# Order of the wide and narrow matmuls, and of their start and stop flags, in the paired-weight projections of the PE stream (`pairs`)

A Trainium2 kernel in raw Bass, reviewed for correctness before it was run.

## The reference

~~~python
import jax
import jax.numpy as jnp
from jax import lax
import numpy as np
D_MODEL = 1024
BATCH = 1
SEQ = 256
DEPTH = 1
D_MIX = 2 * D_MODEL
EPS = 1e-6
NEG_INF = -1e30
ATT_WIDTH = D_MIX // 4
ATT_HEAD_DIM = 64
ATT_HEADS = ATT_WIDTH // ATT_HEAD_DIM
MOBA_BLOCK = 256
MOBA_TOPK = 3
MOBA_Q_CHUNK = 32
SSM_WIDTH = D_MIX // 2
SSM_HEAD_DIM = 64
SSM_HEADS = SSM_WIDTH // SSM_HEAD_DIM
SSM_GROUPS = 2
SSM_STATE = 128
SSM_CONV = 4
SSM_CHUNK = 128
SSM_CONV_DIM = SSM_WIDTH + 2 * SSM_GROUPS * SSM_STATE
MLSTM_WIDTH = D_MIX // 4
MLSTM_HEAD_DIM = 128
MLSTM_HEADS = MLSTM_WIDTH // MLSTM_HEAD_DIM
MLSTM_CONV = 4
MLSTM_CHUNK = 128
FFN_HIDDEN = 11 * D_MODEL // 4
FFN_CONV = 3
PROJ_SIZES = (ATT_WIDTH, ATT_WIDTH, ATT_WIDTH,
              SSM_WIDTH, SSM_CONV_DIM, SSM_HEADS,
              2 * MLSTM_WIDTH, MLSTM_WIDTH, MLSTM_WIDTH,
              MLSTM_HEADS, MLSTM_HEADS)
P_IN = sum(PROJ_SIZES)
kernel_name = "hybrid_moba_ssd_mlstm_convglu"
def rmsnorm(x, w):
    xf = x.astype(jnp.float32)
    y = xf * lax.rsqrt(jnp.mean(xf * xf, axis=-1, keepdims=True) + EPS)
    return (y * w.astype(jnp.float32)).astype(x.dtype)
def causal_dwconv(x, w, b):
    k_width, chans = w.shape
    y = lax.conv_general_dilated(x, w[:, None, :].astype(x.dtype), window_strides=(1,),
                                 padding=[(k_width - 1, 0)],
                                 dimension_numbers=('NWC', 'WIO', 'NWC'),
                                 feature_group_count=chans)
    return y + b.astype(x.dtype)
def split_columns(t, sizes):
    offs = np.cumsum(np.array(sizes))[:-1]
    return jnp.split(t, [int(o) for o in offs], axis=-1)
def moba_attention(q, k, v):
    bsz, seq, heads, dh = q.shape
    n_blocks = -(-seq // MOBA_BLOCK)
    n_gate = max(n_blocks, MOBA_TOPK)
    pad = n_blocks * MOBA_BLOCK - seq
    q = q.transpose(0, 2, 1, 3)
    k = jnp.pad(k.transpose(0, 2, 1, 3), ((0, 0), (0, 0), (0, pad), (0, 0)))
    v = jnp.pad(v.transpose(0, 2, 1, 3), ((0, 0), (0, 0), (0, pad), (0, 0)))
    k_blocks = k.reshape(bsz, heads, n_blocks, MOBA_BLOCK, dh)
    v_blocks = v.reshape(bsz, heads, n_blocks, MOBA_BLOCK, dh)
    k_mean = jnp.mean(k_blocks.astype(jnp.float32), axis=3)
    k_mean = jnp.pad(k_mean, ((0, 0), (0, 0), (0, n_gate - n_blocks), (0, 0)))
    n_chunks = seq // MOBA_Q_CHUNK
    q_chunks = jnp.moveaxis(q.reshape(bsz, heads, n_chunks, MOBA_Q_CHUNK, dh), 2, 0)
    b_idx = jnp.arange(bsz)[:, None, None, None]
    h_idx = jnp.arange(heads)[None, :, None, None]
    slot = jnp.arange(MOBA_TOPK + 1)
    is_routed = slot < MOBA_TOPK
    key_off = jnp.arange(MOBA_BLOCK)
    block_ids = jnp.arange(n_gate)
    scale = dh ** -0.5
    def attend_chunk(args):
        qc, c = args
        start = c * MOBA_Q_CHUNK
        own = start // MOBA_BLOCK
        q_pos = start + jnp.arange(MOBA_Q_CHUNK)
        gate = jnp.einsum('bhqd,bhnd->bhqn', qc.astype(jnp.float32), k_mean)
        gate = jnp.where(block_ids < own, gate, NEG_INF)
        _, top_idx = lax.top_k(gate, MOBA_TOPK)
        top_idx = jnp.minimum(top_idx, n_blocks - 1)
        own_idx = jnp.full(top_idx.shape[:-1] + (1,), own, dtype=top_idx.dtype)
        sel = jnp.concatenate([top_idx, own_idx], axis=-1)
        k_sel = k_blocks[b_idx, h_idx, sel]
        v_sel = v_blocks[b_idx, h_idx, sel]
        s = jnp.einsum('bhqd,bhqrkd->bhqrk', qc, k_sel,
                       preferred_element_type=jnp.float32) * scale
        causal = (own * MOBA_BLOCK + key_off)[None, :] <= q_pos[:, None]
        valid = jnp.where(is_routed[None, :, None], (slot < own)[None, :, None],
                          causal[:, None, :])
        p = jax.nn.softmax(jnp.where(valid, s, NEG_INF), axis=(-2, -1))
        return jnp.einsum('bhqrk,bhqrkd->bhqd', p.astype(v_sel.dtype), v_sel)
    out = lax.map(attend_chunk, (q_chunks, jnp.arange(n_chunks)))
    return out.transpose(1, 0, 3, 2, 4).reshape(bsz, seq, heads * dh)
def mamba2_ssd(z, xbc, dt_raw, conv_w, conv_b, dt_bias, a_log, d_skip, norm_w):
    bsz, seq, _ = z.shape
    hpg = SSM_HEADS // SSM_GROUPS
    n_chunks = seq // SSM_CHUNK
    xbc = jax.nn.silu(causal_dwconv(xbc, conv_w, conv_b)).astype(jnp.float32)
    xs, b_in, c_in = jnp.split(xbc, [SSM_WIDTH, SSM_WIDTH + SSM_GROUPS * SSM_STATE], axis=-1)
    xs = xs.reshape(bsz, n_chunks, SSM_CHUNK, SSM_GROUPS, hpg, SSM_HEAD_DIM)
    b_in = b_in.reshape(bsz, n_chunks, SSM_CHUNK, SSM_GROUPS, SSM_STATE)
    c_in = c_in.reshape(bsz, n_chunks, SSM_CHUNK, SSM_GROUPS, SSM_STATE)
    dt = jax.nn.softplus(dt_raw.astype(jnp.float32) + dt_bias.astype(jnp.float32))
    dt = dt.reshape(bsz, n_chunks, SSM_CHUNK, SSM_GROUPS, hpg)
    a = -jnp.exp(a_log.astype(jnp.float32)).reshape(SSM_GROUPS, hpg)
    log_decay = jnp.cumsum(dt * a, axis=2)
    x_dt = xs * dt[..., None]
    causal = jnp.tril(jnp.ones((SSM_CHUNK, SSM_CHUNK), dtype=bool))[:, :, None, None]
    seg = log_decay[:, :, :, None] - log_decay[:, :, None, :]
    decay = jnp.exp(jnp.where(causal, seg, -jnp.inf))
    cb = jnp.einsum('bclgn,bcsgn->bclsg', c_in, b_in)
    y = jnp.einsum('bclsg,bclsge,bcsgep->bclgep', cb, decay, x_dt)
    to_end = jnp.exp(log_decay[:, :, -1:] - log_decay)
    chunk_states = jnp.einsum('bclgn,bclge,bclgep->bcgepn', b_in, to_end, x_dt)
    chunk_decay = jnp.exp(log_decay[:, :, -1])
    def carry_state(state, inp):
        s_chunk, d_chunk = inp
        return state * d_chunk[..., None, None] + s_chunk, state
    init = jnp.zeros((bsz, SSM_GROUPS, hpg, SSM_HEAD_DIM, SSM_STATE), jnp.float32)
    _, start = lax.scan(carry_state, init,
                        (jnp.moveaxis(chunk_states, 1, 0), jnp.moveaxis(chunk_decay, 1, 0)))
    start = jnp.moveaxis(start, 0, 1)
    y = y + jnp.einsum('bclgn,bcgepn,bclge->bclgep', c_in, start, jnp.exp(log_decay))
    y = y + xs * d_skip.astype(jnp.float32).reshape(SSM_GROUPS, hpg)[:, :, None]
    y = y.reshape(bsz, seq, SSM_WIDTH) * jax.nn.silu(z.astype(jnp.float32))
    y = rmsnorm(y.reshape(bsz, seq, SSM_GROUPS, SSM_WIDTH // SSM_GROUPS),
                norm_w.reshape(SSM_GROUPS, SSM_WIDTH // SSM_GROUPS))
    return y.reshape(bsz, seq, SSM_WIDTH).astype(z.dtype)
def mlstm_chunkwise(qk_pre, v, o_pre, i_pre, f_pre, conv_w, conv_b, i_bias, f_bias, norm_w):
    out_dtype = o_pre.dtype
    bsz, seq, _ = v.shape
    n_chunks = seq // MLSTM_CHUNK
    shp = (bsz, n_chunks, MLSTM_CHUNK, MLSTM_HEADS, MLSTM_HEAD_DIM)
    gshp = shp[:-1]
    qk = jax.nn.silu(causal_dwconv(qk_pre, conv_w, conv_b)).astype(jnp.float32)
    q, k = jnp.split(qk, 2, axis=-1)
    q = q.reshape(shp)
    k = k.reshape(shp) * (MLSTM_HEAD_DIM ** -0.5)
    v = v.astype(jnp.float32).reshape(shp)
    log_i = (i_pre.astype(jnp.float32) + i_bias.astype(jnp.float32)).reshape(gshp)
    log_f = jax.nn.log_sigmoid(f_pre.astype(jnp.float32) + f_bias.astype(jnp.float32)).reshape(gshp)
    cum_f = jnp.cumsum(log_f, axis=2)
    tot_f = cum_f[:, :, -1]
    a = tot_f[:, :, None] - cum_f + log_i
    m_loc = jnp.max(a, axis=2)
    w_loc = jnp.exp(a - m_loc[:, :, None])
    c_loc = jnp.einsum('bclh,bclhd,bclhe->bchde', w_loc, v, k)
    n_loc = jnp.einsum('bclh,bclhe->bche', w_loc, k)
    def carry_state(carry, inp):
        c_st, n_st, m_st = carry
        cl, nl, ml, gc = inp
        m_new = jnp.maximum(gc + m_st, ml)
        s_old = jnp.exp(gc + m_st - m_new)
        s_new = jnp.exp(ml - m_new)
        new = (c_st * s_old[..., None, None] + cl * s_new[..., None, None],
               n_st * s_old[..., None] + nl * s_new[..., None],
               m_new)
        return new, carry
    init = (jnp.zeros((bsz, MLSTM_HEADS, MLSTM_HEAD_DIM, MLSTM_HEAD_DIM), jnp.float32),
            jnp.zeros((bsz, MLSTM_HEADS, MLSTM_HEAD_DIM), jnp.float32),
            jnp.zeros((bsz, MLSTM_HEADS), jnp.float32))
    _, (c_start, n_start, m_start) = lax.scan(
        carry_state, init,
        (jnp.moveaxis(c_loc, 1, 0), jnp.moveaxis(n_loc, 1, 0),
         jnp.moveaxis(m_loc, 1, 0), jnp.moveaxis(tot_f, 1, 0)))
    c_start = jnp.moveaxis(c_start, 0, 1)
    n_start = jnp.moveaxis(n_start, 0, 1)
    m_start = jnp.moveaxis(m_start, 0, 1)
    causal = jnp.tril(jnp.ones((MLSTM_CHUNK, MLSTM_CHUNK), dtype=bool))[:, :, None]
    d = cum_f[:, :, :, None] - cum_f[:, :, None, :] + log_i[:, :, None, :]
    d = jnp.where(causal, d, -jnp.inf)
    inter = cum_f + m_start[:, :, None]
    m_row = jnp.maximum(jnp.max(d, axis=3), inter)
    w_intra = jnp.exp(d - m_row[:, :, :, None])
    w_inter = jnp.exp(inter - m_row)
    scores = jnp.einsum('bcthd,bcshd->bctsh', q, k) * w_intra
    num = (jnp.einsum('bctsh,bcshd->bcthd', scores, v)
           + w_inter[..., None] * jnp.einsum('bchde,bcthe->bcthd', c_start, q))
    den = jnp.sum(scores, axis=3) + w_inter * jnp.einsum('bche,bcthe->bcth', n_start, q)
    h = num / jnp.maximum(jnp.abs(den), jnp.exp(-m_row))[..., None]
    h = rmsnorm(h, norm_w.reshape(MLSTM_HEADS, MLSTM_HEAD_DIM))
    h = jax.nn.sigmoid(o_pre.astype(jnp.float32)).reshape(shp) * h
    return h.reshape(bsz, seq, MLSTM_WIDTH).astype(out_dtype)
def conv_glu(h, w_up, conv_w, conv_b, w_down):
    gate, val = jnp.split(jnp.einsum('bsd,df->bsf', h, w_up), 2, axis=-1)
    gate = causal_dwconv(gate, conv_w, conv_b)
    return jnp.einsum('bsf,fd->bsd', jax.nn.gelu(gate, approximate=False) * val, w_down)
def setup_inputs(seed: int = 0) -> dict:
    key = jax.random.key(seed)
    ks = jax.random.split(key, 24)
    f32 = jnp.float32
    def nrm(k, shape, scale):
        return jax.random.normal(k, shape, f32) * scale
    def gain(k, shape):
        return 1.0 + 0.02 * jax.random.normal(k, shape, f32)
    dt0 = jnp.exp(jax.random.uniform(ks[7], (DEPTH, SSM_HEADS), f32,
                                     minval=float(np.log(1e-3)), maxval=float(np.log(1e-1))))
    return {
        "x": jax.random.normal(ks[0], (BATCH, SEQ, D_MODEL), f32),
        "norm1_w": gain(ks[1], (DEPTH, D_MODEL)),
        "w_in": nrm(ks[2], (DEPTH, D_MODEL, P_IN), D_MODEL ** -0.5),
        "q_norm_w": gain(ks[3], (DEPTH, ATT_HEAD_DIM)),
        "k_norm_w": gain(ks[4], (DEPTH, ATT_HEAD_DIM)),
        "ssm_conv_w": nrm(ks[5], (DEPTH, SSM_CONV, SSM_CONV_DIM), SSM_CONV ** -0.5),
        "ssm_conv_b": nrm(ks[6], (DEPTH, SSM_CONV_DIM), 0.02),
        "ssm_dt_bias": dt0 + jnp.log(-jnp.expm1(-dt0)),
        "ssm_a_log": jnp.log(jax.random.uniform(ks[8], (DEPTH, SSM_HEADS), f32, minval=1.0, maxval=16.0)),
        "ssm_d": gain(ks[9], (DEPTH, SSM_HEADS)),
        "ssm_norm_w": gain(ks[10], (DEPTH, SSM_WIDTH)),
        "mlstm_conv_w": nrm(ks[11], (DEPTH, MLSTM_CONV, 2 * MLSTM_WIDTH), MLSTM_CONV ** -0.5),
        "mlstm_conv_b": nrm(ks[12], (DEPTH, 2 * MLSTM_WIDTH), 0.02),
        "mlstm_i_bias": nrm(ks[13], (DEPTH, MLSTM_HEADS), 0.1),
        "mlstm_f_bias": jnp.linspace(3.0, 6.0, MLSTM_HEADS, dtype=f32)[None, :]
                        + nrm(ks[14], (DEPTH, MLSTM_HEADS), 0.02),
        "mlstm_norm_w": gain(ks[15], (DEPTH, MLSTM_WIDTH)),
        "w_out": nrm(ks[16], (DEPTH, D_MIX, D_MODEL), D_MIX ** -0.5),
        "norm2_w": gain(ks[17], (DEPTH, D_MODEL)),
        "ffn_w_up": nrm(ks[18], (DEPTH, D_MODEL, 2 * FFN_HIDDEN), D_MODEL ** -0.5),
        "ffn_conv_w": nrm(ks[19], (DEPTH, FFN_CONV, FFN_HIDDEN), FFN_CONV ** -0.5),
        "ffn_conv_b": nrm(ks[20], (DEPTH, FFN_HIDDEN), 0.02),
        "ffn_w_down": nrm(ks[21], (DEPTH, FFN_HIDDEN, D_MODEL), FFN_HIDDEN ** -0.5),
    }
def reference(x, norm1_w, w_in, q_norm_w, k_norm_w, ssm_conv_w, ssm_conv_b, ssm_dt_bias,
              ssm_a_log, ssm_d, ssm_norm_w, mlstm_conv_w, mlstm_conv_b, mlstm_i_bias,
              mlstm_f_bias, mlstm_norm_w, w_out, norm2_w, ffn_w_up, ffn_conv_w, ffn_conv_b,
              ffn_w_down):
    bsz, seq, _ = x.shape
    for l in range(DEPTH):
        h = rmsnorm(x, norm1_w[l])
        proj = jnp.einsum('bsd,dp->bsp', h, w_in[l])
        (aq, ak, av, z, xbc, dt_raw, m_qk, m_v, m_o, m_i, m_f) = split_columns(proj, PROJ_SIZES)
        head_shape = (bsz, seq, ATT_HEADS, ATT_HEAD_DIM)
        aq = rmsnorm(aq.reshape(head_shape), q_norm_w[l])
        ak = rmsnorm(ak.reshape(head_shape), k_norm_w[l])
        y_att = moba_attention(aq, ak, av.reshape(head_shape))
        y_ssm = mamba2_ssd(z, xbc, dt_raw, ssm_conv_w[l], ssm_conv_b[l], ssm_dt_bias[l],
                           ssm_a_log[l], ssm_d[l], ssm_norm_w[l])
        y_mlstm = mlstm_chunkwise(m_qk, m_v, m_o, m_i, m_f, mlstm_conv_w[l], mlstm_conv_b[l],
                                  mlstm_i_bias[l], mlstm_f_bias[l], mlstm_norm_w[l])
        mix = jnp.concatenate([y_att, y_ssm, y_mlstm], axis=-1)
        x = x + jnp.einsum('bsm,md->bsd', mix, w_out[l])
        h = rmsnorm(x, norm2_w[l])
        x = x + conv_glu(h, ffn_w_up[l], ffn_conv_w[l], ffn_conv_b[l], ffn_w_down[l])
    return x
_drawn_inputs = setup_inputs
def setup_inputs(seed=0):
    import zlib
    import numpy as np
    out = dict(_drawn_inputs(seed))
    spreads = {}
    factors = {'q_norm_w': 8.0,
     'k_norm_w': 8.0,
     'ssm_conv_b': 2.985,
     'ssm_d': 5.652,
     'ssm_norm_w': 4.766,
     'mlstm_conv_b': 8.0,
     'mlstm_i_bias': 8.0,
     'mlstm_norm_w': 8.0,
     'norm2_w': 4.333,
     'ffn_conv_b': 6.151}
    for name, (base, spread) in spreads.items():
        noise = np.random.default_rng([zlib.crc32(name.encode()), seed]).standard_normal(out[name].shape)
        drawn = base * np.exp(spread * noise) if base else spread * noise
        out[name] = jnp.asarray(drawn.astype(out[name].dtype))
    for name, factor in factors.items():
        out[name] = (out[name] * factor).astype(out[name].dtype)
    return out
~~~

## The kernel before

This version passed the check below.

Parts that the change does not touch are left out, as marked.

~~~python
from contextlib import ExitStack
import concourse.bass as bass
from concourse import mybir
F32 = mybir.dt.float32
F32R = mybir.dt.float32r
ACT = mybir.ActivationFunctionType
ALU = mybir.AluOpType
AX = mybir.AxisListType
P = 128
EPS = 1e-6
NEG = -1e30
def columns(D, SH):
    AW, SW = D // 2, D
    MW = D // 2
    o_z = 3 * AW
    o_xbc = o_z + SW
    o_dt = o_xbc + SW + 4 * P
    o_mqk = o_dt + SH
    o_mv = o_mqk + 2 * MW
    o_mo = o_mv + MW
    o_if = o_mo + MW
    GC = 512
    groups = [o_xbc, o_xbc + GC, o_xbc + 2 * GC, o_mqk, o_mqk + GC, o_mv, 0, AW, o_mo, 2 * AW, o_z, o_z + GC]
    return groups, o_dt, o_if
OUT_PAIRS = [0, 12, 14, 2, 4, 6, 8, 10]
def build(nc, A, out):
    _, T, D = A["x"].shape
    NT = T // P
    KD = D // P
    AW, DH = D // 2, 64
    AH = AW // DH
    SW = D
    SH, NG = SW // 64, 2
    MW = D // 2
    MH = MW // P
    FH = A["w_down"].shape[0] * 2
    FC = FH // P
    FJ = FC // 2
    GC = 512
    SCALE_A = DH ** -0.5
    SCALE_M = float(P) ** -0.5
    VA = 132
    assert (T, D, SH, AH, MH) == (256, 1024, 16, 8, 4) and FC % 2 == 0 and FJ % 2 == 1
    GROUPS, _, _ = columns(D, SH)
    NCONV = 5
    G_MV, G_AQ, G_AK, G_MO, G_AV, G_Z = 5, 6, 7, 8, 9, 10
    U_Z = 2 * G_Z
    U_OUT = 2 * len(GROUPS)
    U_FFN = U_OUT + len(OUT_PAIRS)
    SPLIT = (512, 400)
    POOL_UNITS = (5, 6, 7, 8, 9, 10, 12, U_FFN + 1)
    NR = 3
    with ExitStack() as ctx:
        def sb(name, shape, dt=F32):
            return ctx.enter_context(nc.sbuf_tensor(name, shape, dt))
        def sem(name):
            return ctx.enter_context(nc.semaphore(name))
# ... lines 58 to 112 left out
        EL = xw_b[:, 0:1024].rearrange("p (c l) -> p c l", c=KD)
# ... lines 114 to 132 left out
        pj = [ctx.enter_context(nc.psum_tensor(f"pj{i}", [P, 1024], F32)) for i in range(2)]
        mx = [ctx.enter_context(nc.psum_tensor(f"mx{i}", [P, 1024], F32)) for i in range(2)]
# ... lines 135 to 144 left out
        C_DT, C_LD, C_DTE = (0, 16), (32, 48), 80
        C_G, C_ENM, C_WI = (96, 100), (104, 108), 112
# ... lines 147 to 166 left out
        ld_rows = nc.dram_tensor("ld_rows", [1, SH * T], F32)
        m_rows_d = nc.dram_tensor("m_rows_d", [1, MH * T], F32)
# ... lines 169 to 177 left out
        def step_unit(i, c):
            return i * 3 + (U_FFN + 2 + c)
        def step_slot(c):
            return (U_FFN + 2 + c) % NR
        def landed(u):
# ... lines 183 to 185 left out
        def up_count(i, h):
            return U_FFN + h + 1 if isinstance(i, int) and i == 0 else i * 3 + (U_FFN + h)
        def part_of(ps, part):
            return ps.rearrange("p (j x) -> p j x", j=2)[:, :, part * T:(part + 1) * T]
        def score_home(h):
# ... lines 191 to 195 left out
        def high(h, part):
            return part_of(pj[h][:, :], part)
        def conv_home(u):
            return {3: mx[1], 4: mx[0], 5: pj[0], 7: mx[1], 9: pj[0]}.get(u, pj[1])
        def conv_block(g, b, i):
# ... lines 201 to 205 left out
        TAIL = [(0, 0, 512), (0, 512, 512), (1, 0, 512), (1, 512, 256), (1, 768, 256)]
# ... lines 207 to 229 left out
        def _(sp):
# ... lines 231 to 258 left out
            for u in range(1, U_OUT):
                slot_free(u)
                sp.dma_start(wraw[:, u % NR, :], in_unit(u)).then_inc(wdma[u % NR], 16)
                if u == 1:
                    sp.dma_start(par[:, :], A["par"][:, :]).then_inc(s.par_in, 16)
                for job, args in rows_jobs.get(u, []):
                    job(*args)
            for i in range(len(OUT_PAIRS)):
                slot_free(U_OUT + i)
                sp.dma_start(wraw[:, (U_OUT + i) % NR, :], out_unit(i)).then_inc(wdma[(U_OUT + i) % NR], 16)
            def load_up(u, slot, j, half):
                slot_free(u)
# ... lines 271 to 291 left out
        NCONST = 10
        @block.gpsimd
        def _(pool):
# ... lines 295 to 313 left out
            pool.wait_ge(s.w0_in0, 16)
            pool.tensor_copy(whi[:, 0, 0:512], wraw[:, 0, 0:512]).then_inc(s.w0_first, 1)
            pool.wait_ge(s.w24_hi, 1)
            pool.wait_ge(s.w0_lo, 4)
# ... lines 318 to 345 left out
        def _(act):
            def split(u, slot=None, count=None):
                if slot is None:
                    slot, count = u % NR, landed(u)
                act.wait_ge(wdma[slot], count)
                if not isinstance(u, int) or u >= NR:
                    act.wait_ge(s.unit_done, u - NR + 1)
                nc.scalar.copy(whi[:, slot, :], wraw[:, slot, :]).then_inc(s.hi_done, 1)
            def row_norm(ready, ssq, ms, rt, col, between=None):
                for t in range(NT):
                    if t and between:
# ... lines 357 to 362 left out
                    nc.scalar.activation(r, r, ACT.Sqrt).then_inc(rt, 1)
            def transposed_hi(ps_sem, hi_sem, dst, pcol, banks, only=None):
                for b in range(banks) if only is None else [only]:
                    act.wait_ge(ps_sem, b + 1)
# ... lines 367 to 370 left out
            def group_computed(g):
                act.wait_ge(s.unit_done, 2 * g + 2)
            def conv_params(g, b, i, tap):
                c = (g - 3 if g >= 3 else g) * 4 + 2 * b + i
                return (p_mcw + 8 * tap + c, p_mcb + c) if g >= 3 else (p_scw + 12 * tap + c, p_scb + c)
            def conv_low(u):
                act.wait_ge(s.unit_done, u + 1)
                if u >= 4:
                    act.wait_ge(s.conv_sum, u - 3)
                nc.scalar.copy(conv_half(u), part_of(conv_home(u), 1)).then_inc(s.conv_low, 1)
            def conv_base(g, b):
                if g:
# ... lines 383 to 444 left out
            def mv_copy():
                group_computed(G_MV)
                nc.scalar.copy(vaug[:, :, :, 0:P],
                               pj[G_MV % 2][:, :].rearrange("p (c h d) -> p c h d", c=NT, h=MH)).then_inc(s.mv_ready, 1)
            def cst_copy():
                act.wait_ge(s.cst_ps, 1)
# ... lines 451 to 454 left out
            def qk_square(g):
                group_computed(g)
                nc.scalar.activation(qk_rows[:, g - G_AQ, :], pj[g % 2][:, :], ACT.Square).then_inc(s.qk_sq, 1)
            def qk_root(i):
                act.wait_ge(s.qk_ms, i + 1)
# ... lines 460 to 465 left out
            def av_copy():
                group_computed(G_AV)
                nc.scalar.copy(v_att, pj[G_AV % 2][:, :].rearrange("p (c n) -> p c n", c=NT)).then_inc(s.av_ready, 1)
            def mo_evac():
                group_computed(G_MO)
                nc.scalar.activation(so, pj[G_MO % 2][:, :].rearrange("p (c n) -> p c n", c=NT), ACT.Sigmoid).then_inc(s.mo_ready, 1)
            def z_table():
                nc.scalar.preload_act_table(ACT.Silu)
            def exp_table():
                nc.scalar.preload_act_table(ACT.Exp)
            def z_low(i):
                act.wait_ge(s.unit_done, U_Z + i + 1)
                nc.scalar.copy(szT[:, 2 * i:2 * i + 2, :], high(i % 2, 1)).then_inc(s.z_low, 1)
            def z_silu(g):
# ... lines 480 to 598 left out
            def piece_hi(u, k):
# ... lines 600 to 603 left out
                cs = slice(k * 512, (k + 1) * 512)
                nc.scalar.copy(whi[:, u, cs], wraw[:, u, cs]).then_inc((s.w0_hi, s.w1_hi)[u], 1)
            def h_hi(c):
                act.wait_ge(s.hT_ps, c + 1 if c < 4 else KD)
# ... lines 608 to 663 left out
            def low_copy(i, h):
                act.wait_ge(s.unit_done, up_count(i, h))
                nc.scalar.copy(low[:, h, :, :], high(h, 1)).then_inc(s.low_copied, 1)
            def gate_base(i, b):
# ... lines 668 to 672 left out
            def last_gate(i, b):
                for k in range(2):
# ... lines 675 to 685 left out
                    nc.scalar.copy(gT_hi[:, b, k, :], glu[:, k, :]).then_inc(s.ghi, 1)
            def gate_act(i, first=False):
                act.wait_ge(s.gconv, i + 1)
                if not first:
                    act.wait_ge(s.glo, i)
                nc.scalar.activation(glu, acc[:, 0, :, :], ACT.Gelu).then_inc(s.gact, 1)
            def gate_hi(i, b):
                act.wait_ge(s.gprod, i + 1)
                nc.scalar.copy(gT_hi[:, b, :, :], glu).then_inc(s.ghi, 1)
            def step(i, b, first=False, last=False):
                low_copy(i, 1)
                if not first:
# ... lines 698 to 713 left out
        def _(dve):
# ... lines 715 to 723 left out
            def heads(ap, k):
                return ap.unsqueeze(2).to_broadcast([P, ap.shape[1], k])
            def split(u, slot=None):
                if isinstance(u, int) and u in POOL_UNITS:
                    return
# ... lines 729 to 731 left out
                nc.vector.tensor_tensor(wlo[:, slot, :], wraw[:, slot, :], whi[:, slot, :].bitcast(F32),
                                        ALU.subtract).then_inc(s.lo_done, 1)
            def row_norm(ssq, ms, rt, rows, col, before=None):
                for t in range(NT):
                    if before:
# ... lines 737 to 741 left out
                    link(nc.vector.reciprocal(r, r))
                    nc.vector.tensor_scalar(xn[:, t, :], x_sb[:, t, :], r, None, ALU.mult).then_inc(rows, 1)
            def transposed_lo(hi_sem, lo_sem, dst_hi, dst_lo, pcol, banks, only=None):
                for b in range(banks) if only is None else [only]:
                    dve.wait_ge(hi_sem, 2 * b + 2)
# ... lines 747 to 751 left out
            def rows_softplus():
# ... lines 753 to 756 left out
                link(nc.vector.scalar_tensor_tensor(out=r_u[:, 0, :], in0=bank[0][0:16, 0:T], scalar=bias3[0:16, 0:1], in1=rows_low[0:16, :],
                                                    op0=ALU.add, op1=ALU.add))
                nc.vector.tensor_scalar(r_u[0:8, 1, :], r_u[0:8, 1, :], bias3[0:8, 1:2], None, ALU.subtract).then_inc(s.rows_gates, 1)
                dve.wait_ge(s.rows_gates, 1)
                nc.vector.scalar_tensor_tensor(out=r_e, in0=r_u, scalar=-1.0, in1=r_u, op0=ALU.mult, op1=ALU.max).then_inc(s.rows_abs, 1)
                dve.wait_ge(s.rows_e, 1)
                nc.vector.tensor_scalar(r_v, r_e, 1.0, None, ALU.add).then_inc(s.rows_v, 1)
                dve.wait_ge(s.rows_v, 1)
                link(nc.vector.scalar_tensor_tensor(out=r_e, in0=r_v, scalar=1.0, in1=r_e, op0=ALU.subtract, op1=ALU.subtract))
# ... lines 766 to 782 left out
            def cols_copy():
# ... lines 784 to 786 left out
                def both(at, n):
                    return cols[:, at:at + 2 * n].rearrange("p (c x) -> p c x", c=2)
                nc.vector.tensor_scalar(both(C_LD[0], 16), two(32, 16), -1.0, None, ALU.mult).then_inc(s.cols_ready, 1)
                nc.vector.tensor_copy(both(C_DT[0], 16), two(0, 16)).then_inc(s.cols_ready, 1)
                nc.vector.tensor_copy(cols[:, C_DTE:C_DTE + 16], bank[0][:, 2 * P:2 * P + 16]).then_inc(s.cols_ready, 1)
# ... lines 792 to 813 left out
            def xs_evac(c, half):
# ... lines 815 to 822 left out
                d = C_DT[c] + 8 * half
                nc.vector.tensor_tensor(of(xdt[:, c, cs]), ps, heads(cols[:, d:d + 8], 64), ALU.mult).then_inc(s.xs_done, 1)
            def skip(g):
                dve.wait_ge(s.conv_act, 2 * g + 2)
# ... lines 827 to 903 left out
            def p_mask(h):
# ... lines 905 to 912 left out
                link(nc.vector.tensor_reduce(sums[:, h, 1:2], p[:, P:384], AX.X, ALU.max))
                nc.vector.tensor_scalar(sums[:, h, 2:4], sums[:, h, 0:2], -SCALE_A, None, ALU.mult).then_inc(s.p_masked, 1)
            def p_scale(h):
                dve.wait_ge(s.p_exp, 2 * h + 2)
                link(nc.vector.reciprocal(sums[:, h, 6:8], sums[:, h, 4:6]))
                for t, (a, b) in enumerate(((0, P), (P, 384))):
                    p = pr[h][:, a:b]
                    nc.vector.tensor_scalar(p, p, sums[:, h, 6 + t:7 + t], None, ALU.mult).then_inc(s.p_scaled, 1)
            def att_lo(r):
                dve.wait_ge(s.att_hi, r + 1)
# ... lines 923 to 949 left out
            def add_att():
                dve.wait_ge(s.unit_done, U_OUT + 4)
                for t in range(NT):
                    nc.vector.tensor_tensor(x_sb[:, t, :], x_sb[:, t, :], pj[t][:, :], ALU.add).then_inc(s.x2_att, 1)
            def add_ssm():
                dve.wait_ge(s.unit_done, U_OUT + 6)
                dve.wait_ge(s.yg_r, 1)
                for t in range(NT):
# ... lines 958 to 1071 left out
            dve.wait_ge(s.root_inv, 1)
            nc.vector.tensor_scalar(rdiag[:, 0, :], ident[:, :], stat[:, 2:3], None, ALU.mult).then_inc(s.diag0, 1)
            inverse_root(1)
            piece_lo(0, 0)
            h_lo(0)
            nc.vector.tensor_scalar(xn[:, 1, right], x_sb[:, 1, right], stat[:, 3:4], None, ALU.mult).then_inc(s.xn_second, 1)
            for k in (1, 2, 3):
                piece_lo(0, k)
# ... lines 1080 to 1091 left out
            def add_mix(half, t):
                if half and t:
                    dve.wait_ge(s.unit_done, U_FFN)
                else:
                    dve.wait_ge(s.x2_ps, 2 * half + t + 1)
                cs = slice(half * 512, (half + 1) * 512)
                dve.wait_ge(s.x2_g0, t + 1)
                nc.vector.scalar_tensor_tensor(out=x_sb[:, t, cs], in0=pj[t][:, cs], scalar=stat[:, 21 + 2 * t:22 + 2 * t],
                                               in1=x_sb[:, t, cs], op0=ALU.mult, op1=ALU.add).then_inc(s.x2_ready, 1)
            def x2_lo(half):
# ... lines 1102 to 1109 left out
            def x2_root():
# ... lines 1111 to 1113 left out
                for t in range(NT):
                    nc.vector.tensor_scalar(rdiag[:, t, :], ident[:, :], stat[:, 38 + t:39 + t], None, ALU.mult).then_inc(s.rdiag_ready, 1)
            add_mix(0, 0)
            add_mix(0, 1)
# ... lines 1118 to 1125 left out
            def halves_sum(i, h):
                dve.wait_ge(s.low_copied, i * 2 + (h + 1))
                if not (isinstance(i, int) and i == 0):
                    dve.wait_ge(s.gprod, i)
                nc.vector.tensor_tensor(gv[:, h, :, :], low[:, h, :, :], high(h, 0), ALU.add).then_inc(s.summed, 1)
# ... lines 1131 to 1152 left out
            def gate_lo(i, b):
                dve.wait_ge(s.ghi, i + 1)
                nc.vector.tensor_tensor(gT_lo[:, b, :, :], glu, gT_hi[:, b, :, :].bitcast(F32), ALU.subtract).then_inc(s.glo, 1)
            def step(i, b, first=False, last=False):
                halves_sum(i, 1)
                gate_scale(i, b)
                if not first:
                    split(step_unit(i, 1), step_slot(1))
                gate_taps(i, b)
                if first:
                    split(step_unit(i, 2), step_slot(2))
                gate_mul(i, b)
                if not first:
                    split(step_unit(i, 2), step_slot(2))
                gate_lo(i, b)
                halves_sum(i + 1, 0)
                if not last:
                    split(step_unit(i + 1, 0), step_slot(0))
            split(step_unit(0, 0))
            halves_sum(0, 0)
# ... lines 1173 to 1190 left out
                nc.vector.tensor_tensor(glu[:, k, :], glu[:, k, :], gv[:, k, 1, :], ALU.mult).then_inc(s.gprod, 1)
                dve.wait_ge(s.ghi, i + 1 + k)
                nc.vector.tensor_tensor(gT_lo[:, b, k, :], glu[:, k, :], gT_hi[:, b, k, :].bitcast(F32), ALU.subtract).then_inc(s.glo, 1)
            def add_out(src, k):
                t, at, n = TAIL[k]
                rows = x_sb[:, t, at:at + n]
                return nc.vector.scalar_tensor_tensor(out=rows, in0=src, scalar=stat[:, 38 + t:39 + t], in1=rows, op0=ALU.mult, op1=ALU.add)
            dve.wait_ge(s.unit_done, U_FFN + 3 * FJ - 1)
            nc.vector.scalar_tensor_tensor(out=x_sb[:, 1, 512:1024], in0=mx[1][:, 512:1024], scalar=stat[:, 39:40], in1=x_sb[:, 1, 512:1024],
                                           op0=ALU.mult, op1=ALU.add).then_inc(s.tail_added, 1)
            for k in range(5):
                dve.wait_ge(s.last_ps, k + 1)
                if k >= 3:
                    dve.wait_ge(s.tail_added, 1)
                add_out(tail_home(k), k).then_inc(s.res_ready, 1)
        @block.tensor
        def _(pe):
            def products(ps, a_hi, a_lo, b_hi, b_lo, start, stop, shared=False):
                pe_mm = nc.tensor.matmul
                pe_mm(ps, a_hi, b_hi, start=start, stop=False, skip_group_check=shared)
                pe_mm(ps, a_hi, b_lo, start=False, stop=False, skip_group_check=shared)
                return pe_mm(ps, a_lo, b_hi, start=False, stop=stop, skip_group_check=shared)
            def channels_first(ps, slot, half, turned=None, pieces=None, between=None):
                for k in range(4):
                    kk = half * 4 + k
                    if k == 1 and between:
                        between()
                    if turned:
                        pe.wait_ge(turned, kk + 1)
                    if pieces:
                        pe.wait_ge(pieces, k + 1)
                    for c in range(4):
                        w = slice(k * 512 + c * P, k * 512 + (c + 1) * P)
                        ins = products(ps[:, c * T:(c + 1) * T], whi[:, slot, w], wlo[:, slot, w], hT_hi[:, kk, :], hT_lo[:, kk, :],
                                       kk == 0 and c % 2 == 0, kk == KD - 1, shared=True)
                return ins
            def tokens_first(ps, slot, half):
                for k in range(4):
                    kk = half * 4 + k
                    w = slice(k * 512, (k + 1) * 512)
                    for t in range(NT):
                        q = slice(t * P, (t + 1) * P)
                        ins = products(ps[:, t * 512:(t + 1) * 512], hT_hi[:, kk, q], hT_lo[:, kk, q],
                                       whi[:, slot, w], wlo[:, slot, w], kk == 0, kk == KD - 1)
                return ins
            def pairs(home, slot, ks, turned=None):
                for k in ks:
                    if turned:
                        pe.wait_ge(turned, k + 1)
                    for j in range(2):
                        w = slice(k * 256 + j * P, k * 256 + (j + 1) * P)
                        ps = home[:, j * 512:(j + 1) * 512]
                        if k < KD - 1:
                            nc.tensor.matmul(ps, whi[:, slot, w], hT[:, k, :, :], start=k == 0, stop=False, skip_group_check=True)
                        ins = nc.tensor.matmul(ps[:, 0:T], wlo[:, slot, w], hT[:, k, 0, :], start=False, stop=False, skip_group_check=True)
                        if k == KD - 1:
                            ins = nc.tensor.matmul(ps, whi[:, slot, w], hT[:, k, :, :], start=False, stop=True, skip_group_check=True)
                return ins
            def rows_times_pair(dst, a_hi, a_lo, slot, first, last, ready=None, z_read=False, ffn=False):
                for k in range(2):
                    if ready:
                        ready(k)
                    for t in range(NT):
                        if z_read and k == 0:
                            pe.wait_ge(s.z_sum, NT + t + 1)
                        q = slice(t * P, (t + 1) * P)
                        for half in range(2):
                            w = slice(k * 1024 + half * 512, k * 1024 + (half + 1) * 512)
                            ins = products(dst[t][:, half * 512:(half + 1) * 512], a_hi[k][:, q], a_lo[k][:, q],
                                           whi[:, slot, w], wlo[:, slot, w], first and k == 0, last and k == 1 and (not ffn or t == half == 1))
                return ins
            def transpose(dst, src, k=P):
                return nc.tensor.transpose(dst, src, ident[0:k, 0:k])
            def mm(dst, a, b, start=True, stop=True):
                return nc.tensor.matmul(dst, a, b, start=start, stop=stop)
            def turn_rows(rows_sem, ps_sem):
                for t in range(NT):
                    pe.wait_ge(rows_sem, t + 1)
                    for c in range(KD):
                        ins = transpose(bank[c // 2][:, (c % 2) * T + t * P:(c % 2) * T + (t + 1) * P], xn[:, t, c * P:(c + 1) * P])
                        if t == NT - 1 and c % 2:
                            ins.then_inc(ps_sem, 1)
            def turn_scaled(t, c):
                return mm(turned_home(c)[:, t * P:(t + 1) * P], x_sb[:, t, c * P:(c + 1) * P], rdiag[:, t, :])
            def turn_first():
                pe.wait_ge(s.diag0, 1)
                for c in range(4):
                    turn_scaled(0, c)
                pe.wait_ge(s.diag1, 1)
                for c in range(4):
                    turn_scaled(1, c).then_inc(s.hT_ps, 1)
            def turn_right(t):
                for c in range(4, KD):
                    ins = transpose(turned_home(c)[:, t * P:(t + 1) * P], xn[:, t, c * P:(c + 1) * P])
                    if t == NT - 1:
                        ins.then_inc(s.hT_ps, 1)
            def first_unit(ps):
                for k in range(4):
                    if k == 1:
                        pe.wait_ge(s.xn_first, 1)
                        turn_right(0)
                        pe.wait_ge(s.xn_second, 1)
# ... lines 1293 to 1298 left out
                    for c in range(4):
                        nc.tensor.matmul(ps[:, c * T:(c + 1) * T], whi[:, 0, k * 512 + c * P:k * 512 + (c + 1) * P], hT_hi[:, k, :],
                                         start=k == 0 and c % 2 == 0, stop=False, skip_group_check=True)
                    pe.wait_ge(s.w0_lo, k + 1)
                    for c in range(4):
                        nc.tensor.matmul(ps[:, c * T:(c + 1) * T], wlo[:, 0, k * 512 + c * P:k * 512 + (c + 1) * P], hT_hi[:, k, :],
                                         start=False, stop=False, skip_group_check=True)
                    pe.wait_ge(s.lo_T, k + 1)
                    for c in range(4):
                        ins = nc.tensor.matmul(ps[:, c * T:(c + 1) * T], whi[:, 0, k * 512 + c * P:k * 512 + (c + 1) * P], hT_lo[:, k, :],
                                               start=False, stop=False, skip_group_check=True)
                return ins
            def small_proj():
                pe.wait_ge(s.w24_lo, 1)
                for k in range(KD):
                    pe.wait_ge(s.lo_T, k + 1)
                    mm(bank[0][:, 0:T], w24_both[:, k, :], hT_hi[:, k, :], k == 0, False)
                    ins = mm(bank[0][:, 0:T], w24_both[:, k, :], hT_lo[:, k, :], False, k == KD - 1)
                ins.then_inc(s.small_ps, 1)
            def cols_turn():
# ... lines 1319 to 1379 left out
            def scores(c):
# ... lines 1381 to 1388 left out
                ins.then_inc(s.sc_ps, 1)
            def four_mm(lhs, rhs, signal, home=1):
                for h in range(MH):
                    ins = mm(mx[home][:, (h // 2) * 512 + (h % 2) * VA:(h // 2) * 512 + (h % 2) * VA + P + 1], lhs(h), rhs(h))
                ins.then_inc(signal, 1)
            def cst():
# ... lines 1395 to 1442 left out
            def o_out(h):
# ... lines 1444 to 1449 left out
                o = out_home(h // 2)[64 * (h % 2):64 * (h % 2) + 64, :]
                mm(o[:, 0:T], v_att[:, 0, 64 * h:64 * h + 64], pT[:, h % 4, 0:T], True, False)
                mm(o[:, P:T], v_att[:, 1, 64 * h:64 * h + 64], pT[:, h % 4, T:384], False, True).then_inc(s.o_ps, 1)
            def ml_turn():
                pe.wait_ge(s.ml_rows, NT)
# ... lines 1455 to 1482 left out
            at(15, scores, 1)
            at(16, num0)
            at(16, qk_turn, 0)
            at(17, qk_turn, 1)
            at(17, int1)
            at(18, num1)
            at(19, y_out, 2)
            at(19, y_out, 3)
            for h in range(4):
                at(18, s_out, h)
            for h in range(4):
                at(20 + h // 2 * 2, pT_out, h)
                at(21, s_out, h + 4)
                at(23, o_out, h)
                at(24, pT_out, h + 4)
            for h in range(4, AH):
                at(25, o_out, h)
            at(23, ml_turn)
            at(26, y_ssq)
            pe.wait_ge(s.consts, 1)
            for _ in range(12):
                mm(bank[3][:, 0:P], ones[:, :], ones[:, :])
            pe.wait_ge(s.consts, 4)
            turn_first()
            read_by = [(s.conv_done, 2 * g + 2) for g in range(NCONV)] + [
                (s.mv_ready, 1), (s.qk_rows, 1), (s.qk_rows, 2), (s.mo_ready, 1), (s.av_ready, 1)]
            freed = {5: 2, 6: 3, 7: 4, 8: 7, 9: 6, 10: 9}
            for u in range(U_OUT):
                g, half = divmod(u, 2)
                if u >= U_Z + NT:
                    pe.wait_ge(s.z_sum, u - U_Z - 1)
                elif u >= U_Z:
                    pe.wait_ge(*read_by[G_Z - NT + u - U_Z])
                    pe.wait_ge(s.p_masked, 2)
                elif u in freed:
                    pe.wait_ge(s.conv_done, freed[u])
                elif half == 0 and g >= NCONV:
                    pe.wait_ge(*read_by[g - 2])
                if u >= 2:
                    lo_ready(pe, u)
                if u == 0:
                    first_unit(pj[0]).then_inc(s.unit_done, 1)
                elif u == 1:
                    channels_first(pj[0], u, half, s.lo_T, s.w1_lo).then_inc(s.unit_done, 1)
                elif u < 2 * NCONV:
                    pairs(conv_home(u), u % NR, range(KD)).then_inc(s.unit_done, 1)
                elif u >= U_Z:
                    pairs(pj[u % 2], u % NR, range(KD)).then_inc(s.unit_done, 1)
                else:
                    tokens_first(pj[g % 2], u % NR, half).then_inc(s.unit_done, 1)
                for job, args in jobs.get(u, []):
                    job(*args)
            def mix(kc):
                if 4 <= kc < 12:
                    return hT_hi[:, kc - 4, :], hT_lo[:, kc - 4, :]
                c = kc if kc < 4 else kc - 8
                return mixT_hi[:, c, :], mixT_lo[:, c, :]
            def mix_ready(kc):
                if kc < 4:
                    pe.wait_ge(s.att_lo, kc + 1)
                elif kc < 12:
                    pe.wait_ge(s.ssmT_lo, kc - 4 + 1)
                else:
                    pe.wait_ge(s.mlT_lo, kc - 12 + 1)
            for i, kc in enumerate(OUT_PAIRS[:-1]):
                u = U_OUT + i
                lo_ready(pe, u)
                parts = [mix(kc), mix(kc + 1)]
                if i == 4:
                    pe.wait_ge(s.yg_ms, 1)
                    pe.wait_ge(s.att_lo, 4)
                if i == 6:
                    pe.wait_ge(s.x2_att, NT)
                rows_times_pair(mx if 4 <= i < 6 else pj, [a for a, _ in parts], [b for _, b in parts], u % NR, i in (0, 4, 6), i in (3, 5),
                                lambda k: mix_ready(kc + k), i == 0).then_inc(s.unit_done, 1)
                for job, args in jobs.get(u, []):
                    job(*args)
            def last_pair(half, t):
                kc, u = OUT_PAIRS[-1], U_FFN - 1
                for k in range(2):
                    a_hi, a_lo = mix(kc + k)
                    w = slice(k * 1024 + half * 512, k * 1024 + (half + 1) * 512)
                    ins = products(pj[t][:, half * 512:(half + 1) * 512], a_hi[:, t * P:(t + 1) * P], a_lo[:, t * P:(t + 1) * P],
                                   whi[:, u % NR, w], wlo[:, u % NR, w], False, k == 1)
                return ins
            def x2_turn(half):
                for t in range(NT):
                    pe.wait_ge(s.x2_ready, 2 * half + t + 1)
                    for c in range(4 * half, 4 * half + 4):
                        ins = transpose(home2(c)[:, t * P:(t + 1) * P], x_sb[:, t, c * P:(c + 1) * P])
                        if t == NT - 1:
                            ins.then_inc(s.h2_ps, 1)
            def spread_r():
                pe.wait_ge(s.rdiag_ready, NT)
                for t in range(NT):
                    ins = mm(bank[3][:, t * P:(t + 1) * P], ones[:, :], rdiag[:, t, :])
                ins.then_inc(s.rbc_ps, 1)
            mix_ready(OUT_PAIRS[-1] + 1)
            lo_ready(pe, U_FFN - 1)
            last_pair(0, 0).then_inc(s.x2_ps, 1)
            last_pair(0, 1).then_inc(s.x2_ps, 1)
            last_pair(1, 0).then_inc(s.x2_ps, 1)
            x2_turn(0)
            last_pair(1, 1).then_inc(s.unit_done, 1)
            def down(i, b, slot, unit, first=False, last=False):
                if first:
                    pe.wait_ge(s.rbc_ready, 1)
                pe.wait_ge(s.glo, i + 1)
                lo_ready(pe, unit)
                rows_times_pair(mx, [gT_hi[:, b, k, :] for k in range(2)], [gT_lo[:, b, k, :] for k in range(2)],
                                slot, first, last, ffn=True).then_inc(s.unit_done, 1)
            pe.wait_ge(s.x2_ready, 2 * NT - 1)
            lo_ready(pe, U_FFN)
            first, rest = range(KD // 2), range(KD // 2, KD)
            pairs(pj[0], U_FFN % NR, first, s.h2_lo)
            x2_turn(1)
            spread_r()
            lo_ready(pe, U_FFN + 1)
            pairs(pj[1], (U_FFN + 1) % NR, first)
            pairs(pj[0], U_FFN % NR, rest, s.h2_lo).then_inc(s.unit_done, 1)
            pairs(pj[1], (U_FFN + 1) % NR, rest).then_inc(s.unit_done, 1)
            def step(i, b, first=False, last=False):
                for h in range(2):
                    pe.wait_ge(s.summed, i * 2 + (h + 1))
                    lo_ready(pe, step_unit(i, h))
                    pairs(pj[h], step_slot(h), range(KD)).then_inc(s.unit_done, 1)
                down(i, b, step_slot(2), step_unit(i, 2), first=first, last=last)
            ffn_steps(pe, step)
            lo_ready(pe, step_unit(FJ - 1, 0))
            b, slot = (FJ - 1) % 2, step_slot(0)
            def tail(k, c):
                t, at, n = TAIL[k]
                q, w = slice(t * P, (t + 1) * P), slice(c * 1024 + at, c * 1024 + at + n)
                return products(tail_home(k), gT_hi[:, b, c, q], gT_lo[:, b, c, q], whi[:, slot, w], wlo[:, slot, w],
                                k >= 3 and c == 0, c == 1)
            pe.wait_ge(s.glo, FJ)
            for k in range(3):
                tail(k, 0)
            pe.wait_ge(s.glo, FJ + 1)
            for k in range(3):
                tail(k, 1).then_inc(s.last_ps, 1)
            pe.wait_ge(s.summed, 2 * FJ)
            for k in (3, 4):
                tail(k, 0)
                tail(k, 1).then_inc(s.last_ps, 1)
def laid_out(inputs):
    import numpy as np
    x = np.ascontiguousarray(inputs["x"])
    D = x.shape[2]
    KD = D // P
    SH = inputs["ssm_d"].shape[1]
    groups, o_dt, o_if = columns(D, SH)
    w_in, w_out = np.asarray(inputs["w_in"])[0], np.asarray(inputs["w_out"])[0]
    w_up, w_down = np.asarray(inputs["ffn_w_up"])[0], np.asarray(inputs["ffn_w_down"])[0]
    FH = w_down.shape[0]
    FC = FH // P
    def rows_to_lines(w, k):
        n = w.shape[0] // (k * P)
        return w.reshape(n, k, P, w.shape[1]).transpose(0, 2, 1, 3).reshape(n * P, k * w.shape[1])
    up = [np.concatenate([w_up[:, j * P:(j + 1) * P], w_up[:, FH + j * P:FH + (j + 1) * P]], axis=1) for j in range(FC)]
    w24 = np.zeros((P, KD, 64), np.float32)
    for c, n, o in ((0, SH, o_dt), (32, 4, o_if + 4), (36, 4, o_if)):
        w24[:, :, c:c + n] = w_in[:, o:o + n].reshape(KD, P, n).transpose(1, 0, 2)
    par = np.zeros((P, P + 4 * FC + 2 + 4 + KD), np.float32)
    col = 0
    for name in ("norm1_w", "norm2_w", "ssm_conv_w", "ssm_conv_b", "mlstm_conv_w", "mlstm_conv_b", "mlstm_norm_w", "ssm_norm_w",
                 "ffn_conv_w", "ffn_conv_b"):
        v = np.asarray(inputs[name]).reshape(-1, P)
        par[:, col:col + v.shape[0]] = v.transpose(1, 0)
        col += v.shape[0]
    for name in ("q_norm_w", "k_norm_w"):
# ... lines 1654 to 1677 left out
def kernel(**inputs):
# ... lines 1679 to 1681 left out
    from concourse.bass_utils import run_bass_kernel_spmd as _run
    nc = _bacc.Bacc("TRN2", target_bir_lowering=False, num_devices=1)
    arrays, args = {}, {}
    for name, laid in laid_out(inputs).items():
        a = _np.ascontiguousarray(laid)
        arrays[f"in_{name}"] = a
        args[name] = nc.dram_tensor(f"in_{name}", a.shape, _mybir.dt.from_np(a.dtype), kind="ExternalInput").ap()
    shape = inputs["x"].shape
    result = nc.dram_tensor("out_x", shape, _mybir.dt.from_np(_np.dtype("float32")), kind="ExternalOutput").ap()
# ... lines 1691 to 1694 left out
~~~

## The change

Each `pairs` unit sums a 512-column product of `whi` with both halves of `hT` and a 256-column product of `wlo` with the high half, in one PSUM bank per `j`. The change drops the special order at the last k, so that every unit now closes with the narrow product, which carries the stop flag and the `unit_done` increment. In selected units (u = 2, u = 22, and h = 0 of every FFN step but the first) the narrow product also goes first. It opens the bank with start, and the wide product follows without start.

~~~diff
--- before.py
+++ after.py
@@ -1232,20 +1232,21 @@
                         q = slice(t * P, (t + 1) * P)
                         ins = products(ps[:, t * 512:(t + 1) * 512], hT_hi[:, kk, q], hT_lo[:, kk, q],
                                        whi[:, slot, w], wlo[:, slot, w], kk == 0, kk == KD - 1)
                 return ins
-            def pairs(home, slot, ks, turned=None):
+            def pairs(home, slot, ks, turned=None, narrow_first=False):
                 for k in ks:
                     if turned:
                         pe.wait_ge(turned, k + 1)
                     for j in range(2):
                         w = slice(k * 256 + j * P, k * 256 + (j + 1) * P)
                         ps = home[:, j * 512:(j + 1) * 512]
-                        if k < KD - 1:
-                            nc.tensor.matmul(ps, whi[:, slot, w], hT[:, k, :, :], start=k == 0, stop=False, skip_group_check=True)
-                        ins = nc.tensor.matmul(ps[:, 0:T], wlo[:, slot, w], hT[:, k, 0, :], start=False, stop=False, skip_group_check=True)
-                        if k == KD - 1:
-                            ins = nc.tensor.matmul(ps, whi[:, slot, w], hT[:, k, :, :], start=False, stop=True, skip_group_check=True)
+                        early = narrow_first and k == 0
+                        if not early:
+                            ins = nc.tensor.matmul(ps, whi[:, slot, w], hT[:, k, :, :], start=k == 0, stop=False, skip_group_check=True)
+                        ins = nc.tensor.matmul(ps[:, 0:T], wlo[:, slot, w], hT[:, k, 0, :], start=early, stop=k == KD - 1, skip_group_check=True)
+                        if early:
+                            ins = nc.tensor.matmul(ps, whi[:, slot, w], hT[:, k, :, :], start=False, stop=False, skip_group_check=True)
                 return ins
             def rows_times_pair(dst, a_hi, a_lo, slot, first, last, ready=None, z_read=False, ffn=False):
                 for k in range(2):
                     if ready:
@@ -1524,11 +1525,11 @@
                     first_unit(pj[0]).then_inc(s.unit_done, 1)
                 elif u == 1:
                     channels_first(pj[0], u, half, s.lo_T, s.w1_lo).then_inc(s.unit_done, 1)
                 elif u < 2 * NCONV:
-                    pairs(conv_home(u), u % NR, range(KD)).then_inc(s.unit_done, 1)
+                    pairs(conv_home(u), u % NR, range(KD), narrow_first=u == 2).then_inc(s.unit_done, 1)
                 elif u >= U_Z:
-                    pairs(pj[u % 2], u % NR, range(KD)).then_inc(s.unit_done, 1)
+                    pairs(pj[u % 2], u % NR, range(KD), narrow_first=u == U_Z + NT).then_inc(s.unit_done, 1)
                 else:
                     tokens_first(pj[g % 2], u % NR, half).then_inc(s.unit_done, 1)
                 for job, args in jobs.get(u, []):
                     job(*args)
@@ -1604,9 +1605,9 @@
             def step(i, b, first=False, last=False):
                 for h in range(2):
                     pe.wait_ge(s.summed, i * 2 + (h + 1))
                     lo_ready(pe, step_unit(i, h))
-                    pairs(pj[h], step_slot(h), range(KD)).then_inc(s.unit_done, 1)
+                    pairs(pj[h], step_slot(h), range(KD), narrow_first=h == 0 and not first).then_inc(s.unit_done, 1)
                 down(i, b, step_slot(2), step_unit(i, 2), first=first, last=last)
             ffn_steps(pe, step)
             lo_ready(pe, step_unit(FJ - 1, 0))
             b, slot = (FJ - 1) % 2, step_slot(0)
~~~

## The check

The check is the build for the chip, then a run in the instruction-level simulator with its race detector on. The run must end, and the outputs must be finite and agree with the reference within bounds. The ways it can end:

A. it passes
B. a data race: two accesses to the same memory (SBUF, PSUM or DRAM) that nothing orders, a PSUM bank conflict among them
C. a semaphore race: a wait that different increments can meet, or an increment or clear that is not ordered with a wait and can change what the wait sees
D. deadlock or hang: instructions wait on each other for ever, whether the build finds the cycle, the simulator stops, or the run times out
E. NaN or inf turns up in an output or on the way
F. wrong values: finite, but they differ from the reference by more than the check allows
G. a read of memory that was never written or still holds another tile's data, or an access out of bounds
H. the build refuses the kernel: no space, an operand or instruction that the hardware rules do not allow, or a check of the builder such as low-precision accumulation
I. the chip stops the program with an error

## The review, before the run

**Written bits under `narrow_first` (most doubtful).** `ps = home[:, j * 512:(j + 1) * 512]` is 512 fp32 columns, or 2 KiB, which is exactly one bank. With `early` true, the first matmul is narrow, on `ps[:, 0:T]` with `start=early`. The Trainium skill's page "PSUM — Partial Sum Buffer" says that a start clears the bits of the whole bank over the written quadrants, not only the columns written. Here M = 128, so all four quadrants are cleared.

After the narrow matmul, columns 0–255 have their bit set and columns 256–511 have it clear. The wide matmul with `start=False` then adds on 0–255 and overwrites 256–511, element by element. That gives wlo·h_hi + whi·h_hi on the left and whi·h_lo on the right, which is the old sum. Stale or never-written data on the right is not added.

The kernel that passed already leans on the same rule. `first_unit` starts only where `c % 2 == 0`, and writes the other half of the bank with start false. The new element is one instruction whose columns are part add and part overwrite. Per-element bits cover that.

**Exactly one start per bank.** For k = 0 with `early`, the narrow has start true and the wide false. For k = 0 without it, the wide has `start=k == 0` and the narrow `start=early`, which is false. For k > 0 both are false. No second start falls in the middle of a sum. The split FFN calls use `first` = 0..3 and `rest` = 4..7 with the default, so k = 0 starts wide once per bank and `rest` never starts.

**Product count.** Each (k, j) still issues one wide and one narrow matmul. At k = 7 the old code skipped the first wide and issued it last. The new code issues it first and only there, because `early` needs k = 0. Nothing is doubled or lost.

**Stop flag.** Stop now sits on the narrow matmul at k = 7, over columns 0–255 only. The skill's page says `last_mm` has no effect on the hardware. For group bookkeeping, all these calls pass `skip_group_check=True`. The unchanged `o_out` opens `o[:, 0:T]` and stops only `o[:, P:T]`, without skipping the check, and that version passed. A stop over part of the columns is therefore accepted.

**Completion.** `ins` is always the last matmul issued: the narrow one at k = 7, j = 1. Matmuls complete in program order, so its `unit_done` increment covers the wide one before it. The old code relied on the same thing for bank j = 0, whose last matmul carried no increment. `low_copy`, `conv_low` and `z_low` read columns 256–511 only after `unit_done`. `halves_sum` reads the left half after `low_copied`. There is still one increment per unit, so `up_count` is unaffected.

**Reuse of the banks.** The waits before each call are unchanged: `conv_done` through `freed`, `s.z_sum` for u = 22 (22 − 20 − 1 = 1), and `s.summed` at `i * 2 + (h + 1)`. They stand before the first matmul whichever one comes first. No write moved ahead of a wait.

**Operands.** For u ≥ 2 `lo_ready(pe, u)` precedes `pairs`. It already guarded the wide product, and `wlo` is made from `whi`. By u = 2, `hT` is complete, since units 0 and 1 waited for `s.lo_T` up to 8. In the FFN split, `turned` is still waited on before both products of each k. The shapes, dtypes and slices are the old ones.

**Flags as Python values.** `u == 2` and `u == U_Z + NT` (22) are plain comparisons of Python integers. `h == 0 and not first` uses the keyword argument `first`, which `down` already branches on while the program is built. A register-valued `i` does not enter the flag.

**Numerics.** Only the order of the fp32 additions changes, by one small term at each end.

Least trust goes to the wide matmul with `start=False` over a bank whose bits are half set.

A 93%, B 1%, C 0.5%, D 0.5%, E 1%, F 2%, G 0.5%, H 1.3%, I 0.2%

Forecast: A

## The result

The version passed the check. It also gave the right result on a Trainium2 chip.

## Which parts matter

Each of these was run through the same check:

- the change without its part at lines 1243 to 1247 (from `if k < KD - 1:`) of the kernel before: passed the check
- the change without its part at lines 1528 to 1530 (from `pairs(conv_home(u), u % NR, range(KD)).then_inc(s.unit_done, 1)`) of the kernel before: passed the check
- the change without its part at lines 1608 to 1608 (from `pairs(pj[h], step_slot(h), range(KD)).then_inc(s.unit_done, 1)`) of the kernel before: passed the check

## Why

The version passed the check and gave the right result on a Trainium2 chip. The places below could have broken it.

**Opening a bank with the narrow product.** With `early` true, the first matmul into the bank is `nc.tensor.matmul(ps[:, 0:T], wlo[:, slot, w], hT[:, k, 0, :], start=early, ...)`. The operand `w` is 128 columns wide, so all four quadrants are written. `ps` is 512 fp32 columns, one whole bank.

By the written-bit rule the review cites, this start clears the bits of columns 0–511 and then sets those of columns 0–255. The wide matmul that follows has `start=False`. It adds on columns 0–255 and overwrites on columns 256–511. The k = 0 result is therefore wlo·h_hi + whi·h_hi on the left and whi·h_lo on the right. Data from the bank's last user cannot enter either half.

**One start per bank.** The wide matmul carries `start=k == 0` only under `if not early`, and the narrow one carries `start=early`. The two conditions exclude each other, and no start occurs for k > 0. Three small slips would have broken this; none was run. The sums below follow from the bit rule, and whether the check's bounds would catch each is not shown:
- If the wide matmul kept start true after an early narrow one, it would overwrite the left half and lose wlo·h_hi of k = 0.
- If the narrow matmul used `start=k == 0` in the ordinary order, it would overwrite whi·h_hi of k = 0 on the left. It would also clear the right half's bits, so the wide matmul of k = 1 would overwrite whi·h_lo of k = 0.
- If start were tied to the first element of `ks`, the FFN calls over `rest` (k = 4..7) would discard the sum of k = 0..3.

**The closing order.** At k = 7 the old code issued narrow and then wide. The new code issues wide and then narrow, each once per `j`. Stop now covers only columns 0–255. `skip_group_check=True` stands on all these calls, and the check accepted this partial stop.

**Completion.** `ins` ends as the narrow matmul of k = 7, j = 1, and `unit_done` rises on it. Matmuls complete in program order, so the wide one before it has landed. That matters because `low_copy`, `conv_low` and `z_low` read columns 256–511 after `unit_done`. Each unit still increments once, so the counts downstream do not change.

**Waits.** No wait moved. `lo_ready` stands before each changed call, so reading `wlo` first is as safe as reading it second. For u = 22 the wait is `s.z_sum` at 22 − 20 − 1 = 1. For the FFN it is `s.summed` at `i * 2 + (h + 1)`. Both precede the first matmul of the unit in either order.

**What the partial runs show.** Three runs passed. The first kept the old body, so `narrow_first` was accepted and ignored. The second used the new body with narrow-first only in the FFN steps. The third used it only at u = 2 and u = 22. None of the three parts left out is needed for the rest to pass. The FFN sites pass without the pair u = 2 and u = 22, and that pair passes without the FFN sites; u = 2 and u = 22 were not separated.

The runs do not test the new closing order with narrow-first off everywhere, and none of them shows what a wrong start flag would do. They also give no timing, so whether the new order is faster is not settled.

## On a chip

The Trainium skill's page "PSUM — Partial Sum Buffer" says the chip raises no error when written bits are mishandled, so a simulator pass leaves open whether one matmul really adds on half its columns and overwrites the other half on silicon. Here the right result on a Trainium2 chip agrees with it. It is not a full proof: an overwrite on the left would lose only wlo·h_hi of k = 0, a small correction whose loss the bounds might not show. No chip run of the versions with a part left out is shown.

## The review in hindsight

The forecast was right. The deciding step was the bit count for the bank: "columns 0–255 have their bit set and columns 256–511 have it clear", followed by reading the wide matmul as part add and part overwrite. It rested on the bank's size, the 128 output partitions and the per-column bits, and all three can be read before any run.

The review also took up the other two places a reader might distrust. It matched the partial stop against `o_out`, whose stop covers only `o[:, P:T]` and which had passed without skipping the check. It also showed that `unit_done` on a narrow matmul still covers the wide one before it.

No real flaw stands out. The precedent from `first_unit` covers starting on one half of a bank and writing the other half without start, but not a single instruction spanning both states. The review said so, and placed its least trust there.

## What to carry to other kernels

When matmuls of different widths that share a PSUM bank are reordered, write down the bit state column by column after each one, and check that the first matmul into the bank carries the start and that no other start falls in those bank quadrants while a sum there is open. Two sums open in one bank over the same quadrants share one start, as in `first_unit`. A narrow start clears the whole bank over its quadrants, so a wider matmul without start overwrites the columns the narrow one did not write. Then check that the signalling matmul is still the last one issued, and that every wait still stands before whichever matmul now goes first.
